# Deferring the router's column transposes and partial logits into the next output-projection pass, and re-timing the residual load and mixer norms

A Trainium2 kernel in Tile, reviewed for correctness before it was run.

## The reference

~~~python
import jax, jax.numpy as jnp
from jax import lax
import numpy as np
D_MODEL = 2048
BATCH = 1
SEQ = 512
DEPTH = 1
CHUNK = 64
LEFT_CHUNKS = 8
BAND = LEFT_CHUNKS + 1
D_MIX = D_MODEL
D_ATTN = D_MIX // 2
D_CONV = D_MIX - D_ATTN
HEAD_DIM = 64
N_HEADS = D_ATTN // HEAD_DIM
REL_CLIP = 256
N_REL = 2 * REL_CLIP + 1
CONV_WIDTH = 3
D_IN_PROJ = 3 * D_ATTN + 3 * D_CONV
N_GROUPS = 4
EXPERTS_PER_GROUP = 8
N_EXPERTS = N_GROUPS * EXPERTS_PER_GROUP
TOP_K_INNER = 2
D_EXPERT = 512
MOE_BLOCK = 128
EPS = 1e-6
NEG_INF = -1e30
kernel_name = "hymba_chunk_attn_shortconv_hiermoe"
def rmsnorm(x, g):
    xf = x.astype(jnp.float32)
    y = xf * lax.rsqrt(jnp.mean(xf * xf, axis=-1, keepdims=True) + EPS)
    return (y * g.astype(jnp.float32)).astype(x.dtype)
def chunk_attention(q, k, v, rel_bias):
    b, s = q.shape[0], q.shape[1]
    nc = s // CHUNK
    qc = q.reshape(b, nc, CHUNK, N_HEADS, HEAD_DIM)
    pad = ((0, 0), (LEFT_CHUNKS, 0), (0, 0), (0, 0), (0, 0))
    kp = jnp.pad(k.reshape(b, nc, CHUNK, N_HEADS, HEAD_DIM), pad)
    vp = jnp.pad(v.reshape(b, nc, CHUNK, N_HEADS, HEAD_DIM), pad)
    k_band = jnp.concatenate([kp[:, o:o + nc] for o in range(BAND)], axis=2)
    v_band = jnp.concatenate([vp[:, o:o + nc] for o in range(BAND)], axis=2)
    qi = jnp.arange(CHUNK)[:, None]
    kj = jnp.arange(BAND * CHUNK)[None, :]
    dist = LEFT_CHUNKS * CHUNK + qi - kj
    idx = jnp.clip(dist, -REL_CLIP, REL_CLIP) + REL_CLIP
    bias = rel_bias[:, idx].astype(jnp.float32)
    key_chunk = jnp.arange(nc)[:, None] - LEFT_CHUNKS + (jnp.arange(BAND * CHUNK) // CHUNK)[None, :]
    valid = key_chunk >= 0
    scale = HEAD_DIM ** -0.5
    scores = jnp.einsum('bnqhd,bnkhd->bnhqk', qc, k_band).astype(jnp.float32) * scale + bias
    scores = jnp.where(valid[None, :, None, None, :], scores, jnp.float32(NEG_INF))
    p = jax.nn.softmax(scores, axis=-1).astype(v.dtype)
    o = jnp.einsum('bnhqk,bnkhd->bnqhd', p, v_band)
    return o.reshape(b, s, N_HEADS * HEAD_DIM)
def short_conv(bg, cg, u, w):
    z = cg * u
    y = lax.conv_general_dilated(
        z, w[:, None, :], window_strides=(1,), padding=[(CONV_WIDTH - 1, 0)],
        dimension_numbers=('NWC', 'WIO', 'NWC'), feature_group_count=D_CONV)
    return bg * y
def hier_moe(h, w_rg, b_rg, w_re, b_re, w_gate, w_up, w_down):
    bsz, s, d = h.shape
    t = bsz * s
    xt = h.reshape(t, d)
    tok = jnp.arange(t)
    glog = (xt @ w_rg + b_rg).astype(jnp.float32)
    gprob = jax.nn.softmax(glog, axis=-1)
    g_sel = jnp.argmax(glog, axis=-1).astype(jnp.int32)
    p_g = gprob[tok, g_sel]
    elog = (xt @ w_re + b_re).astype(jnp.float32).reshape(t, N_GROUPS, EXPERTS_PER_GROUP)
    elog_g = elog[tok, g_sel]
    top_v, top_i = lax.top_k(elog_g, TOP_K_INNER)
    w_tok = p_g[:, None] * jax.nn.softmax(top_v, axis=-1)
    eid = g_sel[:, None] * EXPERTS_PER_GROUP + top_i.astype(jnp.int32)
    n = t * TOP_K_INNER
    flat_e = eid.reshape(-1)
    flat_w = w_tok.reshape(-1)
    flat_tok = (jnp.arange(n) // TOP_K_INNER).astype(jnp.int32)
    order = jnp.argsort(flat_e, stable=True)
    se, stok, sw = flat_e[order], flat_tok[order], flat_w[order]
    counts = jnp.bincount(flat_e, length=N_EXPERTS).astype(jnp.int32)
    starts = jnp.cumsum(counts) - counts
    pcounts = (counts + MOE_BLOCK - 1) // MOE_BLOCK * MOE_BLOCK
    pends = jnp.cumsum(pcounts)
    pstarts = pends - pcounts
    dest = pstarts[se] + jnp.arange(n, dtype=jnp.int32) - starts[se]
    n_blocks = -(-n // MOE_BLOCK) + N_EXPERTS
    npad = n_blocks * MOE_BLOCK
    buf_tok = jnp.full((npad,), t, dtype=jnp.int32).at[dest].set(stok)
    buf_w = jnp.zeros((npad,), jnp.float32).at[dest].set(sw)
    block_e = jnp.minimum(
        jnp.searchsorted(pends, jnp.arange(n_blocks, dtype=jnp.int32) * MOE_BLOCK, side='right'),
        N_EXPERTS - 1).astype(jnp.int32)
    xpad = jnp.concatenate([xt, jnp.zeros((1, d), xt.dtype)], axis=0)
    xb = xpad[buf_tok].reshape(n_blocks, MOE_BLOCK, d)
    def expert_block(args):
        xblk, e = args
        a = jax.nn.silu(xblk @ w_gate[e]) * (xblk @ w_up[e])
        return a @ w_down[e]
    yb = lax.map(expert_block, (xb, block_e))
    y = yb.reshape(npad, d) * buf_w[:, None].astype(xt.dtype)
    out = jnp.zeros((t + 1, d), xt.dtype).at[buf_tok].add(y)[:t]
    return out.reshape(bsz, s, d)
def setup_inputs(seed: int = 0) -> dict:
    key = jax.random.key(seed)
    ks = jax.random.split(key, 18)
    f32 = jnp.float32
    nrm = lambda k, shape, sc: (jax.random.normal(k, shape, f32) * sc).astype(f32)
    return {
        "x": nrm(ks[0], (BATCH, SEQ, D_MODEL), 1.0),
        "norm1": 1.0 + nrm(ks[1], (DEPTH, D_MODEL), 0.02),
        "w_in": nrm(ks[2], (DEPTH, D_MODEL, D_IN_PROJ), D_MODEL ** -0.5),
        "rel_bias": nrm(ks[3], (DEPTH, N_HEADS, N_REL), 0.1),
        "conv_w": nrm(ks[4], (DEPTH, CONV_WIDTH, D_CONV), CONV_WIDTH ** -0.5),
        "g_out_attn": 1.0 + nrm(ks[5], (DEPTH, D_ATTN), 0.02),
        "g_out_conv": 1.0 + nrm(ks[6], (DEPTH, D_CONV), 0.02),
        "w_out": nrm(ks[7], (DEPTH, D_MIX, D_MODEL), D_MIX ** -0.5),
        "norm2": 1.0 + nrm(ks[8], (DEPTH, D_MODEL), 0.02),
        "w_router_group": nrm(ks[9], (DEPTH, D_MODEL, N_GROUPS), D_MODEL ** -0.5),
        "b_router_group": nrm(ks[10], (DEPTH, N_GROUPS), 0.01),
        "w_router_expert": nrm(ks[11], (DEPTH, D_MODEL, N_EXPERTS), D_MODEL ** -0.5),
        "b_router_expert": nrm(ks[12], (DEPTH, N_EXPERTS), 0.01),
        "w_gate": nrm(ks[13], (DEPTH, N_EXPERTS, D_MODEL, D_EXPERT), D_MODEL ** -0.5),
        "w_up": nrm(ks[14], (DEPTH, N_EXPERTS, D_MODEL, D_EXPERT), D_MODEL ** -0.5),
        "w_down": nrm(ks[15], (DEPTH, N_EXPERTS, D_EXPERT, D_MODEL), D_EXPERT ** -0.5),
        "norm_final": 1.0 + nrm(ks[16], (D_MODEL,), 0.02),
    }
def reference(x, norm1, w_in, rel_bias, conv_w, g_out_attn, g_out_conv, w_out, norm2,
              w_router_group, b_router_group, w_router_expert, b_router_expert,
              w_gate, w_up, w_down, norm_final):
    b, s, _ = x.shape
    for l in range(DEPTH):
        h = rmsnorm(x, norm1[l])
        proj = h @ w_in[l]
        q, k, v, bg, cg, u = jnp.split(proj, 6, axis=-1)
        q = q.reshape(b, s, N_HEADS, HEAD_DIM)
        k = k.reshape(b, s, N_HEADS, HEAD_DIM)
        v = v.reshape(b, s, N_HEADS, HEAD_DIM)
        a_out = chunk_attention(q, k, v, rel_bias[l])
        c_out = short_conv(bg, cg, u, conv_w[l])
        mix = jnp.concatenate([rmsnorm(a_out, g_out_attn[l]), rmsnorm(c_out, g_out_conv[l])], axis=-1)
        x = x + mix @ w_out[l]
        h2 = rmsnorm(x, norm2[l])
        x = x + hier_moe(h2, w_router_group[l], b_router_group[l], w_router_expert[l],
                         b_router_expert[l], w_gate[l], w_up[l], w_down[l])
    return rmsnorm(x, norm_final)
_drawn_inputs = setup_inputs
def setup_inputs(seed=0):
    import zlib
    import numpy as np
    out = dict(_drawn_inputs(seed))
    spreads = {}
    factors = {'g_out_attn': 2.93,
     'g_out_conv': 3.88,
     'norm2': 2.875,
     'b_router_group': 6.654,
     'b_router_expert': 7.548,
     'norm_final': 2.907}
    for name, (base, spread) in spreads.items():
        noise = np.random.default_rng([zlib.crc32(name.encode()), seed]).standard_normal(out[name].shape)
        drawn = base * np.exp(spread * noise) if base else spread * noise
        out[name] = __import__('jax').numpy.asarray(drawn.astype(out[name].dtype))
    for name, factor in factors.items():
        out[name] = (out[name] * factor).astype(out[name].dtype)
    return out
~~~

## The kernel before

This version passed the check below.

Parts that the change does not touch are left out, as marked.

~~~python
from contextlib import ExitStack
import numpy as np
import concourse.bass as bass
import concourse.tile as tile
from concourse import mybir
from concourse._compat import with_exitstack
from concourse.masks import make_identity
F32 = mybir.dt.float32
F32R = mybir.dt.float32r
BF = mybir.dt.bfloat16
I32 = mybir.dt.int32
AF = mybir.ActivationFunctionType
ALU = mybir.AluOpType
AX = mybir.AxisListType
PSUM = bass.MemoryType.PSUM
P = 128
S = 512
D = 2048
KT = D // P
NT = S // P
H = 16
DH = 64
NE = 32
NG = 4
EG = 8
SLOT = 64
NOV = 16
RING = 14
HEAVY = (2, 3)
LIGHT = 22
EPS = 1e-6
NEG = -1e30
OUT = -1e30
NONE = 4096.0
_COLS = [("g1", 16), ("gout", 16), ("g2", 16), ("nf", 16), ("cw", 24), ("rb", 36),
         ("iota1", 64), ("desc", 32), ("ecol", 1), ("tok", 4), ("eidx", 32), ("thr", 8), ("rev", 32), ("cap", 32)]
_OFF = {}
# ... lines 38 to 41 left out
NSM = _n
@with_exitstack
def tile_hymba_moe_layer(ctx, tc, xr, xT, smalls, wr, b3, wv, wt, wo, wgu, wd, out):
    nc = tc.nc
    def pool(stack, name, bufs=1, space=None, side="left"):
        kw = dict(name=name, bufs=bufs, reuse_waits="tile", side=side)
        if space is not None:
            kw["space"] = space
        return stack.enter_context(tc.tile_pool(**kw))
    cs = pool(ctx, "cs")
    sm = cs.tile([P, NSM], F32, name="sm")
# ... lines 53 to 55 left out
    ident = cs.tile([P, P], F32, name="ident")
    tri = cs.tile([P, P], BF, name="tri")
    onesb = cs.tile([P, P], BF, name="onesb")
    onesf = cs.tile([P, 1], F32, name="onesf")
    mhalf = cs.tile([P, 8], F32, name="mhalf")
    esel = cs.tile([P, NE], F32, name="esel")
    rs1 = cs.tile([P, NT], F32, name="rs1")
    ssq1 = cs.tile([P, NT], F32, name="ssq1")
    sac = cs.tile([P, 2 * NT], F32, name="sac")
    ssq2 = cs.tile([P, NT, 4], F32, name="ssq2")
    rs2 = cs.tile([P, NT], F32, name="rs2")
# ... lines 67 to 70 left out
    P3 = p3p.tile([P, 3 * 4096], F32, name="P3")
    AT = P3[:, 0:4096].rearrange("p (c s) -> p c s", c=8)
    CT = P3[:, 4096:8192].rearrange("p (c s) -> p c s", c=8)
    PTv = P3[:, 4096:8192].rearrange("p (h j s) -> p h j s", h=2, j=4)
    V = P3[:, 8192:12288].rearrange("p (t c) -> p t c", t=NT)
    XR = P3[:, 0:8192].rearrange("p (t c) -> p t c", t=NT)
# ... lines 77 to 79 left out
    rstdB = whp.tile([P, S], F32, name="rstdB")
    accs = whp.tile([P, 2 * S], F32, name="accs")
    accA, accC = accs[:, 0:S], accs[:, S:2 * S]
    phA = ExitStack()
    hp = pool(phA, "hp", side="right")
    hTc = [None] * 4
    for c in range(4):
        hTc[c] = (hp.tile([P, 4, S], F32R, name=f"hTh{c}"), hp.tile([P, 4, S], F32R, name=f"hTl{c}"))
    def hT(a, kt):
        return hTc[kt // 4][a][:, kt % 4, :]
    def load_w(src, shape):
        raw = wrp.tile(shape, F32, name="raw", tag="raw", bufs=2)
        nc.sync.dma_start(raw, src)
        return raw
    def split_w(raw_slice, shape):
        hi = whp.tile(shape, F32R, name="whi", tag="whi", bufs=3)
        lo = whp.tile(shape, F32R, name="wlo", tag="wlo", bufs=3)
        nc.scalar.copy(hi, raw_slice)
        nc.vector.tensor_tensor(lo, raw_slice, hi.bitcast(F32), ALU.subtract)
        return hi, lo
# ... lines 100 to 106 left out
    xTr = ip.tile([P, KT, S], F32, name="xTr")
    nc.sync.dma_start(sm, smalls)
    make_identity(nc, ident)
    nc.vector.memset(mhalf, -0.5)
    nc.vector.memset(onesf, 1.0)
    nc.vector.tensor_scalar(esel, smc("eidx"), smc("ecol"), None, ALU.is_equal)
    nc.vector.memset(onesb, 1.0)
    nc.gpsimd.memset(tri, 1.0)
# ... lines 115 to 117 left out
    warm = psV.tile([P, S], F32, name="warm", tag="pv")
    nc.vector.memset(rstdB, 0.0)
    for _ in range(3):
        nc.tensor.matmul(warm, rstdB[:, 0:P], rstdB, start=True, stop=True)
    nc.scalar.copy(ssq1[:, 0:1], onesf)
    def split_x(k):
        nc.scalar.activation(hT(0, k), xTr[:, k, :], AF.Copy, scale=g1[:, k:k + 1])
# ... lines 125 to 130 left out
    def load_first():
        raw = wrp.tile([P, 4, S], F32, name="raw", tag="raw", bufs=2)
        ws = []
        for k, n in ((0, 1), (1, 1), (2, 2)):
            nc.sync.dma_start(xTr[:, k:k + n, :], xT[:, k:k + n, :])
            nc.sync.dma_start(raw[:, k:k + n, :], wv[0, 0, :, k:k + n, :])
            if k % 2 == 0:
                ws.append([whp.tile([P, 2, S], F32R, name=m, tag=m, bufs=3) for m in ("whi", "wlo")])
            hi, lo = (w[:, k % 2:k % 2 + n, :] for w in ws[-1])
            for j in range(n):
                split_x(k + j)
            nc.scalar.copy(hi, raw[:, k:k + n, :])
            nc.vector.tensor_tensor(lo, raw[:, k:k + n, :], hi.bitcast(F32), ALU.subtract)
        return ws
    def rstd1():
# ... lines 146 to 151 left out
        rp = psT.tile([P, S], F32, name="pst", tag="pst")
        for t in range(NT):
            nc.tensor.transpose(rp[:, P * t:P * t + P], rs1[:, t:t + 1].to_broadcast([P, P]), ident)
        nc.vector.tensor_copy(rstdB, rp)
    PASS = ((0, 0), (0, 1), (1, 0))
    fill = []
    def run_fill(n):
        for _ in range(min(n, len(fill))):
            fill.pop(0)()
    def drain_fill():
        run_fill(len(fill))
    def proj_v(b):
        ps = [pp.tile([P, S], F32, name="pp", tag="pp") for _ in range(NT)]
        for c in range(4):
            first = b == 0 and c == 0
            if first:
                ws = load_first()
# ... lines 169 to 172 left out
            for hf in range(2):
                w = ws[hf] if first else split_w(raw[:, 2 * hf:2 * hf + 2, :], [P, 2, S])
                for j in range(2):
                    kt = 4 * c + 2 * hf + j
                    for t in range(NT):
                        for n, (a, bb) in enumerate(PASS):
                            nc.tensor.matmul(ps[t], hT(a, kt)[:, P * t:P * t + P], w[bb][:, j, :],
                                             start=kt == 0 and n == 0, stop=kt == KT - 1 and n == 2)
        if b == 0:
            rstd1()
        for t in range(NT):
            nc.scalar.activation(V[:, t, S * b:S * b + S], ps[t], AF.Copy, scale=rs1[:, t:t + 1])
    def proj_t(hb, nfill=None):
        ps = [pp.tile([P, S], F32, name="pp", tag="pp") for _ in range(2)]
        raws = [load_w(wt[hb, c], [P, 8, 256]) for c in range(2)]
        ws = [split_w(raws[0][:, 0:4, :], [P, 4, 256])]
        for s4 in range(4):
            if s4 < 3:
                o = 4 * ((s4 + 1) % 2)
                ws.append(split_w(raws[(s4 + 1) // 2][:, o:o + 4, :], [P, 4, 256]))
            w = ws[s4]
            for j in range(4):
                kt = 4 * s4 + j
                for ct in range(2):
                    for n, (bb, a) in enumerate(PASS):
                        nc.tensor.matmul(ps[ct], w[bb][:, j, P * ct:P * ct + P], hT(a, kt),
                                         start=kt == 0 and n == 0, stop=kt == KT - 1 and n == 2)
                if nfill:
                    run_fill(nfill[kt % len(nfill)])
        return ps
    proj_v(0)
# ... lines 204 to 209 left out
    FR = (1, 1, 1, 2)
    LAG = 3
    def attn_unit(bt3, l1, r1, r2, i):
        n = P * (i + 1)
        s = psS.tile([P, S], F32, name="s", tag="s")
# ... lines 215 to 217 left out
        pt = ap.tile([P, S], F32, name="pt", tag="pt", bufs=4)
        mx = ap.tile([P, 1], F32, name="mx", tag="mx", bufs=6)
        rsum = ap.tile([P, 1], F32, name="rsum", tag="rsum", bufs=6)
# ... lines 221 to 223 left out
        nc.vector.reciprocal(rsum, rsum)
        nc.vector.tensor_scalar(pt[:, 0:n], pt[:, 0:n], rsum, None, ALU.mult)
        return pt
    def attn_tr(pt, i, par):
        n = P * (i + 1)
        tp = psT.tile([P, S], F32, name="pst", tag="pst")
        for j in range(i + 1):
            nc.tensor.transpose(tp[:, P * j:P * j + P], pt[:, P * j:P * j + P], ident)
        nc.scalar.copy(PTv[:, par, 0:i + 1, P * i:P * i + P],
                       tp[:, 0:n].rearrange("p (j s) -> p j s", j=i + 1))
    def attn_pv(ct):
        pv = psV.tile([P, S], F32, name="pv", tag="pv")
# ... lines 236 to 240 left out
        sq = ap.tile([P, S], F32, name="sq", tag="tmp", bufs=2)
        nc.scalar.copy(AT[:, ct, :], pv)
        nc.scalar.activation(sq, pv, AF.Square)
        nc.gpsimd.tensor_tensor(accA, accA, sq, ALU.add)
    def attention(g, L1, R1, R2):
        seq = []
        for c in range(2):
            ct = 2 * g + c
            bts = []
            for par in range(2):
                bt3 = ap.tile([P, S], F32, name="bt3", tag="bt3", bufs=3)
                nc.sync.dma_start(bt3, b3[ct, :, par, :])
                bts.append(bt3)
            for i in range(NT):
                for par in range(2):
                    box = []
                    hh = 2 * c + par
                    seq.append((lambda i=i, hh=hh, b=bts[par], box=box:
                                box.append(attn_unit(b, L1[hh], R1[hh], R2[hh], i)),
                                lambda i=i, par=par, box=box: attn_tr(box[0], i, par), ct))
        for n in range(16 + LAG):
            if n < 16:
                fill.append(seq[n][0])
            if n >= LAG:
                fill.append(seq[n - LAG][1])
                if (n - LAG) % 8 == 7:
                    fill.append(lambda ct=seq[n - LAG][2]: attn_pv(ct))
    for g in range(4):
        L1, R1, R2 = [], [], []
        ps = proj_t(g, FR)
        for c in range(2):
            tmp = ap.tile([P, S], F32, name="tmp", tag="tmp", bufs=2)
            nc.vector.scalar_tensor_tensor(tmp, ps[c], DH ** -0.5, rstdB, ALU.mult, ALU.mult)
            la = ap.tile([P, S], F32R, name="L1", tag="L1", bufs=4)
            lb = ap.tile([P, S], F32R, name="L1", tag="L1", bufs=4)
            nc.scalar.copy(la[0:64], tmp[0:64])
            nc.scalar.copy(lb[64:128], tmp[64:128])
            nc.vector.tensor_tensor(la[64:128], tmp[0:64], la[0:64].bitcast(F32), ALU.subtract)
            nc.vector.tensor_tensor(lb[0:64], tmp[64:128], lb[64:128].bitcast(F32), ALU.subtract)
# ... lines 280 to 282 left out
        for c in range(2):
            tmp = ap.tile([P, S], F32, name="tmp", tag="tmp", bufs=2)
            nc.vector.tensor_tensor(tmp, ps[c], rstdB, ALU.mult)
            for par in range(2):
                lo, hi = 64 * par, 64 * par + 64
                r1 = ap.tile([P, S], F32R, name="R1", tag="R1", bufs=4)
                r2 = ap.tile([P, S], F32R, name="R2", tag="R2", bufs=4)
                nc.scalar.copy(r1[0:64], tmp[lo:hi])
                nc.scalar.copy(r1[64:128], tmp[lo:hi])
                nc.vector.tensor_tensor(r2[0:64], tmp[lo:hi], r1[lo:hi].bitcast(F32), ALU.subtract)
                nc.vector.tensor_tensor(r2[64:128], tmp[lo:hi], r1[lo:hi].bitcast(F32), ALU.subtract)
                R1.append(r1)
                R2.append(r2)
        attention(g, L1, R1, R2)
    gout = smc("gout")
# ... lines 298 to 304 left out
    for hb in range(4):
        us, ys = [], []
        ps = proj_t(8 + hb, FR)
        for c in range(2):
            u = ap.tile([P, S], F32, name="u", tag="u", bufs=2)
            nc.vector.tensor_tensor(u, ps[c], rstdB, ALU.mult)
            us.append(u)
        ps = proj_t(12 + hb, FR)
        for c in range(2):
            ct = 2 * hb + c
            z = ap.tile([P, S + 2], F32, name="z", tag="tmp", bufs=2)
            y = ap.tile([P, S], F32, name="y", tag="R2", bufs=4)
            cg = ap.tile([P, S], F32, name="cg", tag="pt", bufs=4)
# ... lines 318 to 322 left out
            nc.vector.scalar_tensor_tensor(y, z[:, 0:S], cw[:, ct, 0:1], y, ALU.mult, ALU.add)
            ys.append(y)
        ps = proj_t(16 + hb)
        if hb == 3:
# ... lines 327 to 330 left out
            map_ = pool(mixAs, "map", side="right")
            mC, mA = [None] * 4, [None] * 4
            for pl, mm, nm in ((mcp, mC, "mC"), (map_, mA, "mA")):
                for c in range(4):
                    mm[c] = (pl.tile([P, 2, S], F32R, name=f"{nm}h{c}"), pl.tile([P, 2, S], F32R, name=f"{nm}l{c}"))
            for ct in range(8):
                last = mix_split(AT, mA, 0, ct)
            for i in last:
                mixed.enter_context(tc.issue_after(i.ins))
        for c in range(2):
            ct = 2 * hb + c
            bg = ap.tile([P, S], F32, name="bg", tag="pt", bufs=4)
            sq = ap.tile([P, S], F32, name="sqc", tag="pt", bufs=4)
# ... lines 344 to 350 left out
    X = xp.tile([P, NT, D], F32, name="X")
    bt = pool(ctx, "bt")
    def load_b():
        for t in range(NT):
            nc.sync.dma_start(X[:, t, :], xr[:, t, :])
        nc.sync.dma_start(wrr, wr)
        nc.vector.tensor_tensor(wrr, wrr, smc("g2").unsqueeze(2).to_broadcast([P, KT, 64]), ALU.mult)
    wrr = accs.rearrange("p (k c) -> p k c", k=KT)
    psB = ExitStack()
    psR = pool(psB, "psR", bufs=1, space=PSUM, side="right")
    psL = pool(psB, "psL", bufs=1, space=PSUM, side="right")
    psPs = ExitStack()
    psP = pool(psPs, "psP", bufs=6, space=PSUM)
    def norms():
        sps = psR.tile([P, 2 * NT], F32, name="tr", tag="tr")
        for k, acc in enumerate((accA, accC)):
            for t in range(NT):
                nc.tensor.matmul(sps[:, 4 * k + t:4 * k + t + 1], acc[:, P * t:P * t + P], onesf,
                                 start=True, stop=True)
        nc.vector.tensor_copy(sac, sps)
        rsqrt(sac, sac, 1.0 / 1024, 8)
        for ct in range(8):
            mix_split(CT, mC, 8, ct)
    lgp = psL.tile([P, S], F32, name="lgp", tag="lg")
    eye2 = bt.tile([P, 64], F32, name="eye2")
    nc.vector.tensor_tensor(eye2, ident[:, 0:64], ident[:, 64:P], ALU.add)
    def out_half(db, k, m, tail=None):
        ps = [psP.tile([P, S], F32, name="po", tag="po") for _ in range(NT)]
        raws = [load_w(wo[db, 2 * k + c], [P, 4, S]) for c in range(2)]
        ws = [split_w(raws[0][:, 0:2, :], [P, 2, S])]
        def prods(t, ct):
            for n, (a, bb) in enumerate(PASS):
                nc.tensor.matmul(ps[t], m[ct // 2][a][:, ct % 2, P * t:P * t + P], ws[ct // 2][bb][:, ct % 2, :],
                                 start=ct == 0 and n == 0, stop=ct == 7 and n == 2)
        def add(t):
            xs = X[:, t, S * db:S * db + S]
            nc.vector.scalar_tensor_tensor(xs, ps[t], sac[:, 4 * k + t:4 * k + t + 1], xs, ALU.mult, ALU.add)
        for s2 in range(4):
            if s2 < 3:
                o = 2 * ((s2 + 1) % 2)
                ws.append(split_w(raws[(s2 + 1) // 2][:, o:o + 2, :], [P, 2, S]))
            if tail is None or s2 < 2:
                for ct in (2 * s2, 2 * s2 + 1):
                    for t in range(NT):
                        prods(t, ct)
            if db == 0 and k == 0 and s2 == 0:
                norms()
                load_b()
        for t in range(NT):
            if tail is not None:
                prods(t, 4)
                prods(t, 5)
                tail(t, 0)
                prods(t, 6)
                prods(t, 7)
                tail(t, 1)
            add(t)
    er1 = er2 = R2 = None
    nload = [0]
    chunks = {}
    def load_e(src):
        n = nload[0]
        nload[0] += 1
# ... lines 414 to 418 left out
        elif k < 12:
            t = er1.tile([P, 2048], F32, name="ew1", tag="ew1", bufs=2)
        else:
            t = er2.tile([P, 2048], F32, name="ew2", tag="ew2", bufs=2)
# ... lines 423 to 426 left out
    def sumsq(db, t):
        junk = bt.tile([P, S], F32, name="junk", tag="junk", bufs=1)
        nc.scalar.activation(junk, X[:, t, S * db:S * db + S], AF.Square, accum_out=ssq2[:, t, db:db + 1])
    dp = pool(ctx, "dp", space=bass.MemoryType.DRAM)
    xd = dp.tile([S, D], F32, name="xd")
    def keep_rows(t, c0, c1):
        nc.gpsimd.dma_start(xd[P * t:P * t + P, c0:c1], X[:, t, c0:c1])
    for db in range(4):
        out_half(db, 0, mA)
        if db == 0:
            mixed.close()
        if 0 < db < 3:
            prefetch(0, *range(3 * db - 3, 3 * db))
    mixAs.close()
    accp = pool(ctx, "accp")
    R2 = accp.tile([P, NT, D], F32, name="R2")
    for db in range(3):
        out_half(db, 1, mC)
        for t in range(NT):
            sumsq(db, t)
            keep_rows(t, S * db, S * db + S)
        for kt in range(4 * db, 4 * db + 4, 2):
            xt2 = []
            for q in range(2):
                tr = psR.tile([P, S], F32, name="tr", tag="tr")
                for t in range(NT):
                    nc.tensor.transpose(tr[:, P * t:P * t + P], X[:, t, P * (kt + q):P * (kt + q) + P], ident)
                xt2.append(bt.tile([P, S], F32, name="x1T", tag="x1T", bufs=2))
                nc.scalar.copy(xt2[q], tr)
            for q in range(2):
                nc.tensor.matmul(lgp[64 * q:64 * q + 64, :], wrr[:, kt + q, :], xt2[q], start=kt == 0, stop=kt == 10)
        if db < 2:
            prefetch(1, 2 * db, 2 * db + 1)
    ACC = X
    rp = pool(ctx, "rp")
    lgT = bt.tile([P, S], F32, name="lgT", tag="r1", bufs=1)
    nc.scalar.copy(lgT, lgp)
    lps = psR.tile([P, NT, 64], F32, name="lps", tag="tr")
    lg = rp.tile([P, NT, 36], F32, name="lg")
    OHk = [rp.tile([P, NT, NE], BF, name=f"o{k}") for k in range(2)]
    mm = [rp.tile([P, NT], F32, name=f"m{k}") for k in range(3)]
    OH = rp.tile([P, NT, NE], BF, name="OH")
    xts = {}
    def x1_rows(t):
        sumsq(3, t)
        keep_rows(t, 3 * S, D)
        nc.vector.tensor_reduce(rs2[:, t:t + 1], ssq2[:, t, :], AX.X, ALU.add)
        rsqrt(rs2[:, t:t + 1], rs2[:, t:t + 1], 1.0 / D, 1)
        tr = psP.tile([P, 4, P], F32, name="tr3", tag="po")
        for q in range(4):
            nc.tensor.transpose(tr[:, q, :], X[:, t, P * (12 + q):P * (13 + q)], ident)
        xts[t] = bt.tile([P, 4, P], F32, name="x1T", tag="x1T", bufs=2)
        nc.vector.tensor_copy(xts[t][:, 0:2, :], tr[:, 0:2, :])
        nc.scalar.copy(xts[t][:, 2:4, :], tr[:, 2:4, :])
    def first_max(m, src, n):
        o = rp.tile([P, n], F32, name="o", tag=f"o{n}", bufs=2)
        v = rp.tile([P, 1], F32, name="v", tag="v", bufs=4)
# ... lines 484 to 487 left out
    def route(t):
        nc.tensor.matmul(lps[:, t, :], lgT[:, P * t:P * t + P], eye2, start=True, stop=False)
        for q in range(4):
            nc.tensor.matmul(lps[:, t, :], xts[t][:, q, :], wrr[:, 12 + q, :], start=False, stop=q == 3)
        l = lg[:, t, :]
        nc.vector.scalar_tensor_tensor(l, lps[:, t, 0:36], rs2[:, t:t + 1], smc("rb"), ALU.mult, ALU.add)
        o, v = first_max(mm[0][:, t:t + 1], l[:, 0:4], 4)
        nc.vector.tensor_scalar(o, o, v, OUT, ALU.is_lt, ALU.mult)
        em = rp.tile([P, 2, NE], F32, name="em", tag="em", bufs=2)
        nc.vector.tensor_tensor(em[:, 0, :].rearrange("p (g e) -> p g e", g=4),
                                l[:, 4:36].rearrange("p (g e) -> p g e", g=4),
                                o.unsqueeze(2).to_broadcast([P, 4, 8]), ALU.add)
        o1, o2 = OHk[0][:, t, :], OHk[1][:, t, :]
        o, v = first_max(mm[1][:, t:t + 1], em[:, 0, :], NE)
        nc.vector.tensor_scalar(o1, o, v, None, ALU.is_equal)
        nc.vector.scalar_tensor_tensor(em[:, 1, :], o1, OUT, em[:, 0, :], ALU.mult, ALU.add)
        o, v = first_max(mm[2][:, t:t + 1], em[:, 1, :], NE)
        nc.vector.tensor_scalar(o2, o, v, None, ALU.is_equal)
        nc.vector.tensor_tensor(OH[:, t, :], o1, o2, ALU.add)
    def tail(t, h):
        if t:
            (route if h else x1_rows)(t - 1)
    with tc.manual_schedule(engines={mybir.EngineType.PE}):
        out_half(3, 1, mC, tail)
        x1_rows(NT - 1)
        route(NT - 1)
    mixCs.close()
    dense.close()
    er1 = pool(ctx, "er1", side="right")
    er2 = pool(ctx, "er2", side="right")
    ylp = pool(ctx, "ylp")
    wk = pool(ctx, "wk")
    prefetch(1, 4, 5)
    for c, pl, tag, n in ((6, ylp, "Yl", 1), (7, wk, "xg", 2)):
        w = pl.tile([P, D], F32, name="w", tag=tag, bufs=n)
        nc.sync.dma_start(w, wgu[0, c])
        chunks[0].insert(c, w)
    prefetch(1, 6, 7)
    rstack = ExitStack()
# ... lines 527 to 529 left out
    def rt(shape, name, dt=F32, keep=False):
        return (wk if keep else rtp).tile(shape, dt, name=name)
    iota1, tok = smc("iota1"), smc("tok")
    g2b = smc("g2")
    def select(blocks, col):
        n = sum(w for w, _, _ in blocks)
        Sm = wk.tile([P, NT, n], F32, name="Sm", tag="Sm", bufs=2)
# ... lines 537 to 540 left out
    rkp = psL.tile([P, NT, NE], F32, name="rkp", tag="lg")
    RW = rt([P, NT, 2, NE], "RW", keep=True)
    RK, wtok = RW[:, :, 0, :], RW[:, :, 1, :]
    Sm = wk.tile([P, NT, 2 * SLOT], F32, name="Sm", tag="Sm", bufs=2)
    xg = wk.tile([P, KT, 2 * SLOT], F32, name="xg", tag="xg", bufs=2)
    xrow = wk.tile([P, D], F32, name="xrow")
    nc.gpsimd.memset(xrow, 0.0)
    idx = rt([P, 16], "idx", I32, keep=True)
    def fetch_rows(ix, w):
        nc.gpsimd.indirect_dma_start(out=xrow[0:w, :], out_offset=None, in_=xd[:, :],
                                     in_offset=bass.IndirectOffsetOnAxis(ap=ix, axis=0),
                                     bounds_check=S - 1, oob_is_err=False)
    def turn_rows(xg, w, k):
        ps = psX.tile([P, 4, w], F32, name="xps", tag="gx", bufs=3)
        for q in range(4):
            nc.tensor.transpose(ps[:, q, :], xrow[0:w, P * (k + q):P * (k + q) + P], ident[0:w, 0:w])
        nc.vector.tensor_tensor(xg[:, k:k + 4, :], ps,
                                g2b[:, k:k + 4].unsqueeze(2).to_broadcast([P, 4, w]), ALU.mult)
    def gather_units(ix, w):
        fetch_rows(ix, w)
        xg = wk.tile([P, KT, w], F32, name="xg", tag="xg", bufs=2)
        return xg, [lambda k=k: turn_rows(xg, w, k) for k in range(0, KT, 4)]
    def token_of(dst, src, w):
        e = eye2[:, 0:NE]
        nc.vector.tensor_scalar(e[:, 0:w], src, 0.0, NONE, ALU.is_equal, ALU.mult)
        nc.vector.scalar_tensor_tensor(dst, src, -1.0, e[:, 0:w], ALU.add, ALU.add)
    def first_gather(pss, k0, t):
        for i, ps in enumerate(pss):
            for q in range(4):
                kt = k0 + 4 * i + q
                nc.tensor.matmul(ps[:, q, :], X[:, t, P * kt:P * kt + P], Sm[:, t, :],
                                 start=t == 0 and q == 0, stop=t == NT - 1 and q == 3)
            if t == NT - 1:
                kt = k0 + 4 * i
                nc.vector.tensor_tensor(xg[:, kt:kt + 4, :], ps,
                                        g2b[:, kt:kt + 4].unsqueeze(2).to_broadcast([P, 4, P]), ALU.mult)
    with tc.manual_schedule(engines={mybir.EngineType.PE}):
        xps = [psX.tile([P, 4, P], F32, name="xps", tag="gx", bufs=3) for _ in range(2)]
# ... lines 579 to 593 left out
        idp = psX.tile([P, 1], F32, name="idp", tag="dn", bufs=2)
# ... lines 595 to 601 left out
    def run(n):
        for _ in range(min(n, len(todo))):
            todo.pop(0)()
    def gate_up(xg, blocks, ch, fill, pre=None):
        pss = [psX.tile([P, S], F32, name="gu", tag="gx", bufs=3) for _ in blocks]
        for c in range(8):
            w = ch[c].rearrange("p (j g f) -> p j g f", j=2, g=2)
            if pre is not None:
                pre(c)
            for (n, o, _), ps in zip(blocks, pss):
# ... lines 612 to 619 left out
    def act1(n, ps, rcol):
        sg = bt.tile([n, S], F32, name="sg", tag="junk", bufs=1)
        if n == SLOT:
            a = bt.tile([SLOT, S], F32, name="a", tag="r1", bufs=1)
# ... lines 624 to 626 left out
        g2 = bt.tile([SLOT, S], F32, name="g2t", tag="x1T", bufs=2)
        a = g2[0:32, :]
        nc.scalar.copy(g2, ps[64:128, :])
        nc.vector.tensor_tensor(sg, ps[0:32, :], g2[0:32, :], ALU.add)
        nc.scalar.activation(sg, sg, AF.Silu, scale=rcol[0:32])
# ... lines 632 to 634 left out
    def act2(n, a):
        tp = psM.tile([P, 4, n], F32, name="mp", tag="cb", bufs=3)
        for f in range(4):
            nc.tensor.transpose(tp[:, f, :], a[:, P * f:P * f + P], ident[0:n, 0:n])
        aT = wk.tile([P, 4, n], F32, name="aT", tag="aT", bufs=2)
        nc.scalar.copy(aT, tp)
        return aT
    def down(parts, ch, Yh, Yl, mid):
        ws = [ch[8 + db].rearrange("p (f c) -> p f c", f=4) for db in range(4)]
        def block(n, r0, aT, wc, db):
            k = P // n
            ps = psX.tile([P, 256], F32, name="dn", tag="dn", bufs=2)
# ... lines 647 to 663 left out
    def slot_t(Sm, w):
        tp = psM.tile([w, S], F32, name="mp", tag="cb", bufs=3)
        for t in range(NT):
            nc.tensor.transpose(tp[:, P * t:P * t + P], Sm[:, t, :], ident)
        ST = bt.tile([w, S], F32R, name="ST", tag="x1T", bufs=2)
        nc.vector.tensor_copy(ST, tp)
        return ST
    def comb(ST, Yh, Yl, w, t, db):
        sl = slice(S * db, S * db + S)
        cb = psM.tile([P, S], F32, name="cb", tag="cb", bufs=3)
# ... lines 674 to 676 left out
    def comb_units(Sm, Yh, Yl, w):
        box = []
        us = [lambda: box.append(slot_t(Sm, w))]
        for db in range(4):
            for t in range(NT):
                us.append(lambda t=t, db=db: comb(box[0], Yh, Yl, w, t, db))
        return us
    eidx, cap = smc("eidx"), smc("cap")
    NV = NE + len(HEAVY)
    MT = rt([96, 3, NE], "MT")
# ... lines 687 to 697 left out
    Wh = rt([P, NT, len(HEAVY), 3], "Wh", keep=True)
    ovt = None
    def counts():
        cntp = psL.tile([P, NE], F32, name="cntp", tag="lg")
# ... lines 702 to 709 left out
        nc.vector.tensor_reduce(keyc, cmp, AX.X, ALU.add)
        nc.vector.tensor_scalar(cmp, key, keyc, None, ALU.is_gt)
        nc.vector.tensor_reduce(rankc, cmp, AX.X, ALU.add)
        for k in range(3):
            q = slice(NE * k, NE * k + NE)
            nc.vector.tensor_scalar(MT[q, k, :], eidx[q], rankc[q], None, ALU.is_equal)
        nc.vector.tensor_tensor(cnt, cnt, esel, ALU.mult)
        nc.vector.tensor_reduce(cntc, cnt, AX.X, ALU.add)
        return cntc
    def by_tokens():
        tp = psR.tile([64, S], F32, name="rwt", tag="tr")
        for t in range(NT):
            nc.tensor.transpose(tp[:, P * t:P * t + P], RW[:, t, :, :].rearrange("p k e -> p (k e)"), ident)
        T = rt([64, S], "RWT")
        nc.scalar.copy(T, tp)
        return T
    def by_place(cntc, T):
        pl = psL.tile([P, NT + 1, 2, NE], F32, name="pl", tag="lg")
# ... lines 728 to 735 left out
    def weights():
# ... lines 737 to 749 left out
        for k, wgt in enumerate((w1, w2)):
# ... lines 751 to 753 left out
            nc.vector.tensor_tensor(r[:, :, 2, :], OHk[k], tok.unsqueeze(2).to_broadcast([P, NT, NE]), ALU.mult)
            rhs.append(r)
        nc.vector.tensor_tensor(wtok, rhs[0][:, :, 0, :], rhs[1][:, :, 0, :], ALU.add)
        return rhs
    def slots(rhs):
        wt_ = psR.tile([96, P], F32, name="wt", tag="tr")
        for k in range(2):
            tmp = rtp.tile([P, NT, NE], F32, name="tmp", tag="tmp", bufs=1)
# ... lines 762 to 764 left out
            rm = bt.tile([P, NT, 2, SLOT], F32, name="rm", tag="r1", bufs=1)
# ... lines 766 to 768 left out
            for t in range(NT):
                nc.tensor.matmul(wt_, rhs[k][:, t, :, :], rm[:, t, :, :],
                                 start=k == 0 and t == 0, stop=k == 1 and t == NT - 1)
        WT = rt([96, P], "WT")
        nc.scalar.copy(WT, wt_)
        return WT
    def slots_by_place(WT):
        wp = psR.tile([P, 3, NE], F32, name="wp", tag="tr")
# ... lines 777 to 780 left out
    def first(c):
# ... lines 782 to 792 left out
        if c == 7:
            slots_by_place(box["WT"])
    with tc.manual_schedule(engines={mybir.EngineType.PE}), tc.issue_after(sel_end.ins):
        ps_first, = gate_up(xg, [(SLOT, 0, 0)], chunks[0], 0, first)
    rstack.close()
# ... lines 798 to 805 left out
    def order():
        for k in range(4):
            nc.vector.tensor_copy(W32[32 * k:32 * k + 32, 0:NE - LIGHT], WRv[0:32, 0, LIGHT:NE])
        for j, h in enumerate(HEAVY):
            nc.vector.tensor_scalar(RKh[:, :, j:j + 1], RWv[:, :, 0, h:h + 1], -float(SLOT), None, ALU.add)
            nc.vector.tensor_copy(Wh[:, :, j, 0:1], RWv[:, :, 1, h:h + 1])
            nc.vector.tensor_copy(Wh[:, :, j, 1:2], rs2.unsqueeze(2))
# ... lines 813 to 818 left out
        ta = ylp.tile([P, NE, 8], F32, name="ta", tag="Yl", bufs=1)
# ... lines 820 to 834 left out
    def slot_values(dst, rkcol, vals):
        rm = bt.tile([P, NT, 2, SLOT], F32, name="rm", tag="r1", bufs=1)
# ... lines 837 to 839 left out
        lp = psM.tile([P, 3], F32, name="mp", tag="cb", bufs=3)
# ... lines 841 to 843 left out
    def ytile():
        Yh = yhp.tile([P, D], F32R, name="Yh", tag="Yh", bufs=1)
        Yl = ylp.tile([P, D], F32R, name="Yl", tag="Yl", bufs=1)
        return Yh, Yl
    def overflow_tables():
        nonlocal ovt
        ovt = bt.tile([P, 4, NT * NOV], F32, name="ovt", tag="ovt", bufs=1)
        RKo, Wo = (sq3(ovt[:, k, :], NT) for k in range(2))
        ta = yhp.tile([P, D], F32, name="ta", tag="Yh", bufs=1)
        tb = ylp.tile([P, D], F32, name="tb", tag="Yl", bufs=1)
# ... lines 854 to 862 left out
        nc.vector.tensor_tensor(EO, df, xe.unsqueeze(1).to_broadcast([P, NOV, NE]), ALU.is_lt)
        nc.vector.tensor_scalar(ge, df, 0.0, None, ALU.is_ge)
        nc.vector.tensor_tensor(EO, EO, ge, ALU.mult)
        nc.vector.scalar_tensor_tensor(df, df, float(SLOT), cap.unsqueeze(1).to_broadcast([P, NOV, NE]),
# ... lines 867 to 875 left out
    def overflow_block():
        e = nc.sync.value_load(ovi[0:1, 0:1], min_val=0, max_val=NE - 1)
        RKo, Wo, tmp = (sq3(ovt[:, k, :], NT) for k in range(3))
        rhs_o = sq3(ovt[:, 3, 0:3 * NT], NT)
        So = select([(SLOT, 0, 0)], lambda c: RKo[:, :, 0:1])
        nc.vector.tensor_copy(rhs_o[:, :, 0:1], Wo[:, :, 0:1])
        nc.vector.tensor_copy(rhs_o[:, :, 1:2], rs2.unsqueeze(2))
        nc.vector.tensor_copy(rhs_o[:, :, 2:3], tok.unsqueeze(2))
        wro = wk.tile([P, 3], F32, name="wro", tag="wro", bufs=1)
# ... lines 885 to 900 left out
        tmpi = wk.tile([1, NOV], I32, name="shi", tag="shi", bufs=1)
        nc.vector.tensor_copy(tmpi[:, 0:NOV - 1], ovi[:, 1:NOV])
        nc.vector.tensor_copy(ovi[:, 0:NOV - 1], tmpi[:, 0:NOV - 1])
    def overflow():
        nblk = nc.values_load(ctl[0:1, NE:NE + 1], min_val=0, max_val=NOV - 1,
                              skip_runtime_bounds_check_because="1024 picks fill at most 15 further blocks of 64")
        with tc.If(nblk > 0):
            overflow_tables()
            with tc.For_i(0, nblk):
                overflow_block()
            for t in range(NT):
# ... lines 912 to 918 left out
    N = [[full(mids[i], 0), full(mids[i + 1], SLOT)] for i in range(0, len(mids), 2)]
    Hv = [[(h, [(SLOT, 0, h), (32, SLOT, NE + j)]), half(LIGHT + j, 96)] for j, h in enumerate(HEAVY)]
    Q = [[half(c + k, 32 * k) for k in range(4)] for c in range(LIGHT + len(HEAVY), NE, 4)]
# ... lines 922 to 930 left out
    def pump(n):
        used[0] += n
        while nload[0] < len(loads):
# ... lines 934 to 943 left out
            src = wgu[e, c] if c < 8 else wd[e, c - 8]
            chunks.setdefault(pos, []).append(load_e(src.rearrange("o p f -> (o p) f")))
    nfb = None
    ssf = rt([P, NT, 4], "ssf", keep=True)
    rsf = rt([P, NT], "rsf", keep=True)
    prev = []
    def sumsq_f(t, db, src=None):
        jnk = bt.tile([P, S], F32, name="jnk", tag="junk", bufs=1)
        nc.scalar.activation(jnk, ACC[:, t, S * db:S * db + S] if src is None else src, AF.Square, accum_out=ssf[:, t, db:db + 1])
    def rcol(c):
        return WRv[:, 1, c:c + 1]
# ... lines 955 to 961 left out
    def gather_to(g, n):
        while len(g) > 4 - n:
            g.pop(0)()
    def step(p):
        nonlocal cur, prev
        Sm, xg, gu_ = cur
        cur = None
        todo.extend(prev)
        if p:
            cur = rows(p + 1)
            todo.extend([lambda g=cur[2], n=n: gather_to(g, n + 1) for n in range(4)])
        if p == 1:
            for j in range(len(HEAVY)):
                todo.insert(-4 * j - 2, lambda j=j: order_heavy(j))
        Yh, Yl = ytile()
        def pre(c):
# ... lines 978 to 986 left out
        for turn in turns:
            acts = []
            for i in turn:
                e, blocks = units[p][i]
                if p == 0 and i == 0:
                    pss = [ps_first]
                    order()
# ... lines 994 to 996 left out
                pump(8 if p or i else 6)
                acts.append([act1(n, ps, rcol(c)) for (n, _, c), ps in zip(blocks, pss)])
            for i, act in zip(turn, acts):
                e, blocks = units[p][i]
                _, gap, aft, mid = plan[i]
                left -= 1
                if p == 0 and i:
                    gather_to(cur[2], 4)
                if left == 0:
# ... lines 1006 to 1015 left out
    def last_step(p):
# ... lines 1017 to 1019 left out
        def slot_t2(i):
            tp = psM.tile([P, S], F32, name="mp", tag="cb", bufs=3)
# ... lines 1022 to 1025 left out
            ST = bt.tile([P, S], F32R, name="ST", tag="x1T", bufs=2)
            nc.vector.tensor_copy(ST, tp)
            return ST
        def down1(db, aT, wc, ch, Y):
            w = ch[8 + db].rearrange("p (f c) -> p f c", f=4)
            ps = psX.tile([P, 256], F32, name="dn", tag="dn", bufs=2)
# ... lines 1032 to 1041 left out
        def comb1(ST, Y, t, db):
            sl = slice(S * db, S * db + S)
            cb = psM.tile([P, S], F32, name="cb", tag="cb", bufs=3)
            nc.tensor.matmul(cb, ST[:, P * t:P * t + P], Y[:, sl], start=True, stop=True)
            nc.vector.tensor_tensor(ACC[:, t, sl], ACC[:, t, sl], cb, ALU.add)
        def gain(q):
            tp = psM.tile([P, S], F32, name="mp", tag="cb", bufs=3)
# ... lines 1049 to 1052 left out
        def begin(t):
            ps = psX.tile([P, S], F32, name="end", tag="gx", bufs=3)
# ... lines 1055 to 1057 left out
        for i, (c, blocks) in enumerate(units[p]):
            Y = (yhp, ylp)[i].tile([P, D], F32R, name="Y", tag="YhYl"[2 * i:2 * i + 2], bufs=1)
# ... lines 1060 to 1065 left out
            if i == 0:
                ST = slot_t2(i)
# ... lines 1068 to 1077 left out
        ST = STs[0]
# ... lines 1079 to 1092 left out
    for p in range(len(units)):
        if cur is None:
            cur = rows(p)
        if p == len(units) - 1:
            nfb = wk.tile([P, D], F32, name="nfb", tag="xg", bufs=2)
# ... lines 1098 to 1108 left out
def _layout(inputs):
# ... lines 1110 to 1112 left out
    A = {}
# ... lines 1114 to 1152 left out
_INS = ["xr", "xT", "smalls", "wr", "b3", "wv", "wt", "wo", "wgu", "wd"]
def kernel(**inputs):
# ... lines 1155 to 1157 left out
    A = _layout(inputs)
    nc = _bacc.Bacc("TRN2", target_bir_lowering=False, num_devices=1)
    arrays, args = {}, []
    for name in _INS:
        a = A[name]
        arrays[f"in_{name}_dram"] = a
        args.append(nc.dram_tensor(f"in_{name}_dram", a.shape, mybir.dt.from_np(a.dtype), kind="ExternalInput").ap())
    args.append(nc.dram_tensor("out_0_dram", (P, NT, D), F32, kind="ExternalOutput").ap())
# ... lines 1166 to 1171 left out
~~~

## The change

The change aims to keep TensorE busy during the second half of the output projection. The transposes of finished X columns and their partial router logits no longer follow each `out_half(db, 1, mC)` in a block. They are cut into steps that run between the weight-tile products of the next pass, under a manual PE schedule. The residual and router-weight loads are issued after the first weight slice, and the mixer norms follow one slice later, so that the DMA starts earlier.

~~~diff
--- before.py
+++ after.py
@@ -373,9 +373,10 @@
             mix_split(CT, mC, 8, ct)
     lgp = psL.tile([P, S], F32, name="lgp", tag="lg")
     eye2 = bt.tile([P, 64], F32, name="eye2")
     nc.vector.tensor_tensor(eye2, ident[:, 0:64], ident[:, 64:P], ALU.add)
-    def out_half(db, k, m, tail=None):
+    def out_half(db, k, m, tail=None, between=()):
+        between = list(between)
         ps = [psP.tile([P, S], F32, name="po", tag="po") for _ in range(NT)]
         raws = [load_w(wo[db, 2 * k + c], [P, 4, S]) for c in range(2)]
         ws = [split_w(raws[0][:, 0:2, :], [P, 2, S])]
         def prods(t, ct):
@@ -392,11 +393,14 @@
             if tail is None or s2 < 2:
                 for ct in (2 * s2, 2 * s2 + 1):
                     for t in range(NT):
                         prods(t, ct)
+                    if between:
+                        between.pop(0)()
             if db == 0 and k == 0 and s2 == 0:
+                load_b()
+            if db == 0 and k == 0 and s2 == 1:
                 norms()
-                load_b()
         for t in range(NT):
             if tail is not None:
                 prods(t, 4)
                 prods(t, 5)
@@ -439,29 +443,37 @@
             prefetch(0, *range(3 * db - 3, 3 * db))
     mixAs.close()
     accp = pool(ctx, "accp")
     R2 = accp.tile([P, NT, D], F32, name="R2")
+    xt2 = {}
+    def x1_columns(kt):
+        tr = psR.tile([P, S], F32, name="tr", tag="tr")
+        for t in range(NT):
+            nc.tensor.transpose(tr[:, P * t:P * t + P], X[:, t, P * kt:P * kt + P], ident)
+        xt2[kt] = bt.tile([P, S], F32, name="x1T", tag="x1T", bufs=2)
+        nc.scalar.copy(xt2[kt], tr)
+    def part_logits(kt):
+        for q in range(2):
+            nc.tensor.matmul(lgp[64 * q:64 * q + 64, :], wrr[:, kt + q, :], xt2[kt + q], start=kt == 0, stop=kt == 10)
+    def column_steps(kt):
+        return [lambda: x1_columns(kt),
+                lambda: x1_columns(kt + 1),
+                lambda: (part_logits(kt), x1_columns(kt + 2)),
+                lambda: x1_columns(kt + 3)], lambda: part_logits(kt + 2)
+    steps = ()
     for db in range(3):
-        out_half(db, 1, mC)
+        with tc.manual_schedule(engines={mybir.EngineType.PE}):
+            out_half(db, 1, mC, between=steps)
         for t in range(NT):
             sumsq(db, t)
             keep_rows(t, S * db, S * db + S)
-        for kt in range(4 * db, 4 * db + 4, 2):
-            xt2 = []
-            for q in range(2):
-                tr = psR.tile([P, S], F32, name="tr", tag="tr")
-                for t in range(NT):
-                    nc.tensor.transpose(tr[:, P * t:P * t + P], X[:, t, P * (kt + q):P * (kt + q) + P], ident)
-                xt2.append(bt.tile([P, S], F32, name="x1T", tag="x1T", bufs=2))
-                nc.scalar.copy(xt2[q], tr)
-            for q in range(2):
-                nc.tensor.matmul(lgp[64 * q:64 * q + 64, :], wrr[:, kt + q, :], xt2[q], start=kt == 0, stop=kt == 10)
+        steps, last = column_steps(4 * db)
         if db < 2:
+            steps.append(last)
             prefetch(1, 2 * db, 2 * db + 1)
     ACC = X
     rp = pool(ctx, "rp")
     lgT = bt.tile([P, S], F32, name="lgT", tag="r1", bufs=1)
-    nc.scalar.copy(lgT, lgp)
     lps = psR.tile([P, NT, 64], F32, name="lps", tag="tr")
     lg = rp.tile([P, NT, 36], F32, name="lg")
     OHk = [rp.tile([P, NT, NE], BF, name=f"o{k}") for k in range(2)]
     mm = [rp.tile([P, NT], F32, name=f"m{k}") for k in range(3)]
@@ -504,12 +516,15 @@
         o, v = first_max(mm[2][:, t:t + 1], em[:, 1, :], NE)
         nc.vector.tensor_scalar(o2, o, v, None, ALU.is_equal)
         nc.vector.tensor_tensor(OH[:, t, :], o1, o2, ALU.add)
     def tail(t, h):
+        if t == 0 and h == 0:
+            last()
+            nc.scalar.copy(lgT, lgp)
         if t:
             (route if h else x1_rows)(t - 1)
     with tc.manual_schedule(engines={mybir.EngineType.PE}):
-        out_half(3, 1, mC, tail)
+        out_half(3, 1, mC, tail, steps)
         x1_rows(NT - 1)
         route(NT - 1)
     mixCs.close()
     dense.close()
~~~

## The check

The check is the build for the chip, then a run in the instruction-level simulator with its race detector on. The run must end, and the outputs must be finite and agree with the reference within bounds. The ways it can end:

A. it passes
B. a data race: two accesses to the same memory (SBUF, PSUM or DRAM) that nothing orders, a PSUM bank conflict among them
C. a semaphore race: a wait that different increments can meet, or an increment or clear that is not ordered with a wait and can change what the wait sees
D. deadlock or hang: instructions wait on each other for ever, whether the build finds the cycle, the simulator stops, or the run times out
E. NaN or inf turns up in an output or on the way
F. wrong values: finite, but they differ from the reference by more than the check allows
G. a read of memory that was never written or still holds another tile's data, or an access out of bounds
H. the build refuses the kernel: no space, an operand or instruction that the hardware rules do not allow, or a check of the builder such as low-precision accumulation
I. the chip stops the program with an error

## The review, before the run

**Interleaved column steps.** With `tail=None`, `out_half` has eight `between` points, and `steps` holds at most five entries once `last` is appended. For db = 3 only `s2 < 2` runs products in that loop, which gives four points for four steps. `last()` then runs in `tail(0, 0)`. No step is lost.

**Logit accumulation.** `part_logits` runs with kt = 0, 2, 4, 6, 8, 10 in that order. `start=kt == 0` and `stop=kt == 10` each occur once per half of `lgp`. `nc.scalar.copy(lgT, lgp)` follows `last()`, and `route(0)` reads `lgT` later. This is safe.

**Slots.**
- `x1T` has two slots. `part_logits(kt)` is emitted before `x1_columns(kt + 2)`, so both old tiles are read before they are replaced.
- `tr` has one slot, and each tile is released by its `nc.scalar.copy`.
- `lps` shares that tag and is created before the last four `tr` tiles. It is first written in `route(0)`, after them, so slot order follows the writes.
- `psP` has six slots for the four `ps` tiles of each pass. The missing two come from `add(0)` and `add(1)` of the previous pass, which depend on no later PE work.

No cycle is visible.

**X.** `x1_columns` reads columns whose `add(t)` was emitted in the previous pass. Tile's read-after-write tracking orders them. The row copies and `sumsq` only read.

**load_b before norms.** This place deserves the least trust. The accumulators are `accA, accC = accs[:, 0:S], accs[:, S:2 * S]`. The router weights have no storage of their own: `wrr = accs.rearrange("p (k c) -> p k c", k=KT)`. That is 16 × 64 = 1024 floats per partition, exactly the whole of `accs`.

`load_b()` runs `nc.sync.dma_start(wrr, wr)` and then multiplies `wrr` by g2 in place. Before the change, `norms()` came first, so its matmuls read the sums of squares and the DMA waited for them. Now `load_b()` is emitted at `s2 == 0` and `norms()` at `s2 == 1`.

Tile follows program order faithfully for conflicting accesses such as these. The DMA waits for the last accumulation, overwrites both accumulators, and the `norms()` matmuls wait for the g2 product. Everything is ordered, so there is no race, but the data are wrong. No visible line saves the old sums or rebinds `accA` or `accC`.

**What norms then computes.** `sps` receives the sum over 128 partitions of router weights instead of sums of squares. A router weight has standard deviation 2048^-0.5 ≈ 0.022, and g2 is about 2.9. A column sum is therefore about sqrt(128) × 0.022 × 2.9 ≈ 0.72, with either sign. After the 1/1024 scale it is about ±7e-4, far larger than EPS = 1e-6.

About half the sums in the 36 real router columns are negative. The other 28 columns of each 64 are presumably padding, whose zero sums would give about 1000.

The body of `rsqrt` is not shown. `mhalf`, a tile of -0.5 that is eight wide, matches the call `rsqrt(sac, sac, 1.0 / 1024, 8)` and points to a power of -0.5. A negative base then gives NaN.

**Spread.** `add(t)` multiplies by `sac[:, 4 * k + t:...]`, so roughly a quarter of the token rows in each half of the mix turn NaN in X. `first_gather` contracts over all tokens, and 0 × NaN is NaN, so the damage spreads further. ACC is X, so NaN reaches the output. If `rsqrt` hid the sign, the result would be finite but badly wrong.

**Other.** Emitting `norms()` at `s2 == 1` still precedes every `add(t)` and every use of `mC`, so that delay alone is harmless.

Chances: A 3%, B 2%, C 1%, D 3%, E 78%, F 10%, G 1%, H 1%, I 1%.

Forecast: E

## The result

The version produced NaN or inf.

~~~text
NonfiniteError: sac_67 has 38 nan elements, 29.6875%
~~~

## The repair

A later version passed the same check. Against the failing version:

~~~diff
--- before.py
+++ after.py
@@ -390,22 +390,21 @@
             if s2 < 3:
                 o = 2 * ((s2 + 1) % 2)
                 ws.append(split_w(raws[(s2 + 1) // 2][:, o:o + 2, :], [P, 2, S]))
             if tail is None or s2 < 2:
                 for ct in (2 * s2, 2 * s2 + 1):
                     for t in range(NT):
                         prods(t, ct)
                     if between:
                         between.pop(0)()
-            if db == 0 and k == 0 and s2 == 0:
-                load_b()
             if db == 0 and k == 0 and s2 == 1:
                 norms()
+                load_b()
         for t in range(NT):
             if tail is not None:
                 prods(t, 4)
                 prods(t, 5)
                 tail(t, 0)
                 prods(t, 6)
                 prods(t, 7)
                 tail(t, 1)
             add(t)
~~~

## Why

The fault is the order of two calls in `out_half` for db = 0, k = 0. The failing version runs `load_b()` when `s2 == 0` and `norms()` when `s2 == 1`. The version before the change ran `norms()` first, then `load_b()`, both at `s2 == 0`.

The two calls share memory. `accA, accC = accs[:, 0:S], accs[:, S:2 * S]` hold the sums of squares of the attention and convolution outputs. `wrr = accs.rearrange("p (k c) -> p k c", k=KT)` is the same tile under another view: 16 × 64 = 1024 floats per partition, which is exactly 2 × 512.

The events in code order are these:

1. The mixer phase finishes accumulating into `accs`.
2. `load_b()` issues `nc.sync.dma_start(wrr, wr)` over all of `accs`, then multiplies by g2 in place.
3. `norms()` multiplies `acc[:, P * t:P * t + P]` by `onesf` and obtains column sums of scaled router weights.
4. `rsqrt(sac, sac, 1.0 / 1024, 8)` is then applied to values that may be negative.

Tile tracks the dependencies in that order, so nothing races. The order itself is wrong.

The count in the message fits. 38 at 29.6875% means 128 elements, the size of one column of `sac`. One column holds the sums over the partitions of 128 adjacent float positions of `accs`, which are two `wrr` blocks of 64. The router uses 36 columns of each block (`lps[:, t, 0:36]`). If the other 28 are zero padding, 72 sums carry a random sign, and about 36 should be negative. If all 128 were random, about 64 would be.

In the repair, the two deleted lines that ran `load_b()` at `s2 == 0`, and the added `load_b()` after `norms()`, do the work. They are one move. The norm matmuls again read the sums before the DMA overwrites them, and Tile makes the DMA wait for those reads. This cures the fault, because the sums of squares are consumed intact.

`load_b()` still precedes the first `add(t)`, so X is loaded before it is accumulated into.

The repair leaves `norms()` at `s2 == 1`, and leaves `between`, `column_steps`, `part_logits`, the moved `nc.scalar.copy(lgT, lgp)` and the extra manual PE schedules. The repaired version passed with all of them, so none of them is the cause.

The evidence leaves three things open. The body of `rsqrt` is left out, so how the NaN forms is inferred from `mhalf` and the sign argument. The layout of `wr` is left out, so the zero padding is inferred from the count. Which instruction the simulator stopped at is not stated. A 128-element view would fit the scalar operand `sac[:, 4 * k + t:4 * k + t + 1]` in `add(t)`.

## On a chip

Yes: the overwrite is ordered by the program itself, so a chip would also sum router weights in place of sums of squares, and the mix scales would be wrong. This rests on the code alone; whether a chip would give NaN or a finite wrong value for a negative sum depends on the `rsqrt` body, which is left out, and was not run.

## The review in hindsight

The review was right in letter and cause. The deciding step was to follow `wrr` to its storage: "The router weights have no storage of their own", with the count 16 × 64 = 1024 against the whole of `accs`. It then separated ordering from meaning ("Everything is ordered, so there is no race, but the data are wrong"), which argued against B.

The sign estimate is what put E above F in the forecast. Half of the 36 real columns in each 64 predicts about 28% NaN, and the message says 29.6875%. The padding it marked as presumed is supported by that count.

The remark that delaying `norms()` to `s2 == 1` is harmless was borne out, since the repair keeps that delay and passes. The paragraph on NaN spreading through `first_gather` to the output was not tested, because the run reported `sac` first.

## What to carry to other kernels

When a change swaps two calls or moves a load earlier, resolve every tile it writes to its underlying allocation, including views made by slicing or `rearrange`, and list who still needs the old contents. A framework that orders accesses by program order will faithfully order an overwrite before the read it destroys, so a dependency tracker or race detector does not protect against this. Where two values share storage one after the other, check that the last reader of the first stands before the first writer of the second in the code.
